# A change to a kernel

A Trainium2 kernel in raw Bass. Each change is traced through the code before it is run; then its result is given, and at the end why.

## The inputs

From the reference program:

~~~python
D_MODEL = 1024
BATCH = 1
SEQ = 256
DEPTH = 2
N_MIXERS = 2
HEAD_DIM = 64
N_HEADS = D_MODEL // HEAD_DIM
N_RWKV = (DEPTH + 1) // 2
N_MOBA = DEPTH // 2
DECAY_LORA = max(32, int(round(1.8 * D_MODEL ** 0.5 / 32)) * 32)
AAA_LORA = max(32, int(round(1.8 * D_MODEL ** 0.5 / 32)) * 32)
GATE_LORA = max(32, int(round(0.6 * D_MODEL ** 0.8 / 32)) * 32)
GN_EPS = HEAD_DIM * 1e-5
MOBA_BLOCK = 256
MOBA_TOPK = 3
Q_CHUNK = 128
ROPE_THETA = 10000.0
D_FF = -(-8 * D_MODEL // (3 * 256)) * 256
ALPHA = (2 * DEPTH) ** 0.25
BETA = (8 * DEPTH) ** -0.25
LN_EPS = 1e-5
DEPTH_2 = 1
N_MEM = 256
D_MIX = D_MODEL
ML_HEADS = 4
ML_DH = D_MIX // 2 // ML_HEADS
ML_W = ML_HEADS * ML_DH
ML_CHUNK = 64
CONV_W = 4
FX_HEADS = 8
FX_DH = (D_MIX - ML_W) // FX_HEADS
FX_W = FX_HEADS * FX_DH
Q_BLOCK = 128
X_HEADS = 4
X_DH = D_MODEL // X_HEADS
D_FF_2 = 4 * D_MODEL
EPS = 1e-6
IN_SIZES = (2 * ML_W, ML_W, ML_W, ML_HEADS, ML_HEADS, FX_W, FX_W, FX_W, FX_HEADS)
def setup_inputs(seed=0):
    out = dict(first_inputs(seed))
    for name, value in second_inputs(seed + 1).items():
        if name != "x":
            out[name + "_2"] = value
    return out
def setup_inputs(seed=0):
    import zlib
    import numpy as np
    out = dict(_drawn_inputs(seed))
    spreads = {}
    factors = {'rwkv_w1': 7.351,
     'rwkv_w2': 7.217,
     'rwkv_a0': 5.047,
     'rwkv_k_k': 7.266,
     'rwkv_k_a': 4.284,
     'rwkv_gn_g': 4.895,
     'rwkv_gn_b': 7.794,
     'ml_conv_b_2': 8.0,
     'ml_b_i_2': 64.0,
     'ml_b_f_2': 31.176,
     'fx_b_f_2': 26.648,
     'ln_x_2': 5.053,
     'ln_mem_2': 3.577}
    for name, (base, spread) in spreads.items():
        noise = np.random.default_rng([zlib.crc32(name.encode()), seed]).standard_normal(out[name].shape)
        drawn = base * np.exp(spread * noise) if base else spread * noise
        out[name] = __import__('jax').numpy.asarray(drawn.astype(out[name].dtype))
    for name, factor in factors.items():
        out[name] = (out[name] * factor).astype(out[name].dtype)
    return out
~~~

## The kernel

This version passes the check below. Parts that the changes do not touch are left out, as marked.

~~~python
from contextlib import ExitStack
import numpy as np
import concourse.bass as bass
from concourse import mybir
F32 = mybir.dt.float32
F32R = mybir.dt.float32r
ALU = mybir.AluOpType
ACT = mybir.ActivationFunctionType
AX_X = mybir.AxisListType.X
P = 128
T = 256
TT = T // P
# ... lines 13 to 29 left out
HB = 64
NL = 6
def constants():
# ... lines 33 to 35 left out
    c["ident"] = i == j
# ... lines 37 to 39 left out
    ih, jh = i % HB, np.arange(HB)[None, :]
    for n in range(NL):
        s = 1 << n
        c[f"level{n}"] = (ih // (2 * s) == jh // (2 * s)) & (ih // s < jh // s)
# ... lines 44 to 104 left out
CONST_SETS = {
    "base": ["ident", "causal"],
    "rwkv": ["headones", "strict", "incl"] + [f"level{n}" for n in range(NL)] + ["ident_h", "reset", "headsel"],
# ... lines 108 to 110 left out
    at, out = 0, {}
# ... lines 112 to 123 left out
def build(nc, d, out, upto=99):
    plan, first = weight_plan()
    n_slabs = len(plan)
    with ExitStack() as ctx:
# ... lines 128 to 131 left out
        ps = ctx.enter_context(nc.psum_tensor("ps", [P, 8, 512], F32))
# ... lines 133 to 151 left out
        ident = base_c[:, 0:P]
        causal = base_c[:, P:4 * P]
        with ExitStack() as a_rw:
# ... lines 155 to 176 left out
            with ExitStack() as a:
                dd_m = [sb(f"dd_{n}", [P, TT, 2, 4, HB], where=a) for n in ("a", "b")]
                nt_m, w_m = (sb(n, [P, TT, 4, HB], where=a) for n in ("nt_m", "w_m"))
                off_m = [sb(f"off_{n}", [HB, TT, 4, HB], where=a) for n in ("a", "b")]
# ... lines 181 to 352 left out
        def level_banks(t, at):
            return ps[:, 2 + 2 * t:4 + 2 * t, 2 * HB * at:2 * HB * at + 2 * HB].rearrange("p b (h c) -> p b h c", h=2)
        def by_bank(ap):
            return ap.rearrange("p (b h) c -> p b h c", b=2)
# ... lines 357 to 490 left out
        def _(act):
# ... lines 492 to 655 left out
            def chain_step(g, k):
                z = chain_bank(g, k)
                low, high = slice(0, HB), slice(HB, P)
# ... lines 659 to 679 left out
            def take_near(g):
                n = side_at(g, S_NT)
                act.wait_ge(side_ready, n + 1)
                nc.scalar.copy(nt_m[:, :, :, :].rearrange("p t h c -> p (t h c)"), ps[:, side_bank(n), :]).then_inc(side_act, 1)
            def take_turned(g, slot, t):
                act.wait_ge(inv_taken[t], SLOTS * g + slot + 1)
                nc.scalar.copy(by_bank(dd_m[g % 2][:, t, 1]), level_banks(t, 1)).then_inc(turned_taken[t], 1)
# ... lines 687 to 1182 left out
        def _(dve):
# ... lines 1184 to 1259 left out
                    dve.wait_ge(mix_lo_done, 4)
                V.tensor_tensor_scan(flat(cum), rc("reset"), flat(sw[:, k4, :]), 0.0, ALU.mult, ALU.add).then_inc(cum_ready, 1)
            def modified_k(g):
                dve.wait_ge(k_scale_ready, g + 1)
                V.tensor_tensor(kmod[:, :, :], kmod[:, :, :], k_fm[:, 4 * g:4 * g + 4, :], ALU.mult).then_inc(kmod_ready, 1)
            def normalized_k(g, m):
                at = slice(4 * g + 2 * m, 4 * g + 2 * m + 2)
                dve.wait_ge(norm_taken, g + 1)
                link(V.tensor_scalar(norm_k[:, at, :], norm_k[:, at, :], 1e-12, None, ALU.max))
                link(V.reciprocal(norm_k[:, at, :], norm_k[:, at, :]))
                V.scalar_tensor_tensor(kk[:, at, :], k_fm[:, at, :], pcol("rwkv_k_k", 2 * g + m), norm_k[:, at, :],
                                       ALU.mult, ALU.mult).then_inc(kk_ready, 1)
            def a_tilde(g):
                k4 = slice(4 * g, 4 * g + 4)
                dve.wait_ge(exp_done, g + 1)
                dve.wait_ge(kk_ready, 2 * g + 2)
                dve.wait_ge(kmod_ready, g + 1)
                V.scalar_tensor_tensor(k_fm[:, k4, 0], kk[:, k4, 0], -1.0, first_decay[:, :], ALU.mult, ALU.mult)
                V.scalar_tensor_tensor(k_fm[:, k4, 1:P], kk[:, k4, 1:P], -1.0, e_pos[:, :, 0:P - 1],
                                       ALU.mult, ALU.mult).then_inc(a_ready, 1)
            def y_mean(g):
                dve.wait_ge(chain_taken, chain_at(g, C_Y1) + 1)
                link(V.tensor_reduce(ymean[:, :], y_sb[:, :, :], AX_X, ALU.add))
                V.tensor_scalar(ymean[:, :], ymean[:, :], 1.0 / HD, None, ALU.mult).then_inc(ymean_ready, 1)
            def y_variance(g):
                dve.wait_ge(ysq_ready, g + 1)
                V.tensor_reduce(yvar[:, :], y_sq[:, :, :], AX_X, ALU.add).then_inc(yvar_ready, 1)
            def mix_out_low(g, k=S_YT):
                wait_side(dve, side_at(g, k))
                f = slice(0, T) if g < 3 else tok(int(k == S_YU))
                V.tensor_tensor(mix_lo[:, 2 * g:2 * g + 2, f], (y_fm if g < 3 else y_last_fm)[:, :, f], mix_hi[:, 2 * g:2 * g + 2, f].bitcast(F32),
                                ALU.subtract).then_inc(rwkv_lo_done, 1)
            def last_statistics(t):
                at = slice(4 * t, 4 * t + 4)
                y, mean, y2 = y_last[:, at, :], last_mean[:, at], y_last_sq[:, at, :]
                dve.wait_ge(chain_taken, chain_at(3, (C_Y0, C_Y1)[t]) + 1)
                link(V.tensor_reduce(mean, y, AX_X, ALU.add))
                link(V.scalar_tensor_tensor(y, along(mean, HD), -1.0 / HD, y, ALU.mult, ALU.add))
                link(V.tensor_tensor(y2, y, y, ALU.mult))
                V.tensor_reduce(last_var[:, at], y2, AX_X, ALU.add).then_inc(yvar_ready, 1)
            def last_outputs(t):
                at = slice(4 * t, 4 * t + 4)
                y = y_last[:, at, :]
                dve.wait_ge(ysd_ready, 1 + t)
                link(V.reciprocal(last_rs[:, at], last_sd[:, at]))
                link(V.tensor_tensor(y, y, along(last_rs[:, at], HD), ALU.mult))
                dve.wait_ge(bonus_ready, 1)
                flat2 = y.rearrange("p h c -> p (h c)")
                link(V.tensor_tensor(flat2, flat2, e_neg[:, 2 * t:2 * t + 2, :].rearrange("p a c -> p (a c)"), ALU.mult))
                V.tensor_tensor(flat2, flat2, e_pos[:, 2 * t:2 * t + 2, :].rearrange("p a c -> p (a c)"), ALU.add)\
                 .then_inc(y_ready, 1)
            def take_scores(g):
                dd = dd_m[g % 2]
                n = side_at(g, S_AB)
                dve.wait_ge(side_ready, n + 1)
                V.tensor_tensor(dd[:, :, 0, :, :], ps[:, side_bank(n), :].rearrange("p (t h c) -> p t h c", t=TT, h=4),
                                rc("level0").unsqueeze(1).unsqueeze(1).broadcast_to([P, TT, 4, HB]), ALU.mult).then_inc(side_dve, 1)
                wait_side(dve, n)
                for t in range(TT):
                    four = dd[:, t, 0, :, :]
                    V.tensor_tensor(four, four, over(rc("ident_h"), 4), ALU.add).then_inc(near_taken[t], 1)
            def take_pair(g, k):
                t, n = int(k in (S_BA1, S_KA1)), side_at(g, k)
                for q in range(2):
                    dve.wait_ge(side_ready, n + q + 1)
                    z = ps[:, side_bank(n + q), :].rearrange("p (h s c) -> p h s c", h=2, s=2)
                    at = slice(2 * q, 2 * q + 2)
                    if k in (S_BA0, S_BA1):
                        V.tensor_copy(off_m[g % 2][:, t, at, :], z[0:HB, :, 0, HB:P])
                        ins = V.tensor_tensor(rb[:, g % 2, t, at, :], z[:, :, 1, :], over(rc("incl"), 2), ALU.mult)
                    else:
                        flat2 = z.rearrange("p h s c -> p h (s c)")
                        ins = V.tensor_tensor(akrk_m[g % 2][:, t, at, :, :].rearrange("p h s c -> p h (s c)"), flat2,
                                              over(rc("strict", 0, 2 * P), 2), ALU.mult)
                    ins.then_inc(side_dve, 1)
            def take_half_level(g, slot):
                n, dd = slot // 2 + 1, dd_m[g % 2]
                for t in range(TT):
                    dve.wait_ge(inv_ready[t], SLOTS * g + slot + 1)
                    if slot % 2 == 0:
# ... lines 1340 to 1346 stand in the diff
                V.tensor_tensor(g2_lo[:, :], g2, g2_hi[:, :].bitcast(F32), ALU.subtract)
                low = g2b_s[2 * LORA_B:GB, :]
                V.tensor_tensor(low, g2b[2 * LORA_B:GB], low.bitcast(F32), ALU.subtract).then_inc(gate_lo_done, 1)
            def lo_quarter(i, q):
                at = slice(512 * q, 512 * q + 512)
                dve.wait_ge(hi_done, i + 1)
                ins = V.tensor_tensor(slab_lo(i)[:, at], w_raw[:, i % RAW, at], slab_hi(i)[:, at].bitcast(F32), ALU.subtract)
                if q == 3:
                    ins.then_inc(lo_done, 1)
            decays(0)
            for m in range(2):
                normalized_k(0, m)
            modified_k(0)
            lo(8)
            a_tilde(0)
            lo(9)
            for m in range(2):
                normalized_k(1, m)
            lo(10)
            take_scores(0)
            for m in range(2):
                normalized_k(2, m)
            for g in range(4):
                for slot in range(SLOTS):
                    if slot == SLOTS - 1 and g < 3:
                        take_scores(g + 1)
                    take_half_level(g, slot)
                    if g and slot == 4:
                        gate_low(g - 1)
                    if (g, slot - slot % 4) in LO_QUARTERS:
                        lo_quarter(LO_QUARTERS[g, slot - slot % 4], slot % 4)
                    if g == 0 and slot in (7, 8):
                        normalized_k(3, slot - 7)
                    elif (g, slot) == (1, 6):
                        dve.wait_ge(kk_ready, 8)
                    for n, k in side_steps(g, slot):
                        if k in PAIRS:
                            take_pair(n, k)
                    if g and slot == 5:
                        y_mean(g - 1)
                    elif slot == 5:
                        dve.wait_ge(sig_hi_done, 1)
                        V.tensor_tensor(sig_lo[:, :], sig_g, sig_hi[:, :].bitcast(F32), ALU.subtract)
                        V.tensor_tensor(sig_b[LORA_B:2 * LORA_B, :], sig_g2, sig_b[0:LORA_B, :].bitcast(F32), ALU.subtract)\
                         .then_inc(sig_lo_done, 1)
                    if slot == 4 and g > 1:
                        mix_out_low(g - 2)
                    if g < 3:
                        if slot == 0:
                            decays(g + 1)
                        elif slot == 1:
                            modified_k(g + 1)
                        elif slot == 4:
                            a_tilde(g + 1)
                    if g and slot == 8:
                        y_variance(g - 1)
            gate_low(3)
            lo(first["rwkv_o"] + WS)
            last_statistics(0)
            last_outputs(0)
            mix_out_low(2)
            last_statistics(1)
            mix_out_low(3)
            last_outputs(1)
            lo(first["rwkv_o"] + 1 + WS)
            mix_out_low(3, S_YU)
            def after(i, r=0, per=0):
                lo(refill(i), r, per)
            def add_product(src, scale, t, n, last_slab, product, base=0):
                if t and n:
                    dve.wait_ge(slab_done, last_slab + 1)
                else:
                    dve.wait_ge(bank_done, 3 * (product - 1) + 2 * t + n + 1)
                at = src[:, t, 512 * n:512 * n + 512]
                if product == 7:
                    return V.scalar_tensor_tensor(at, ps[:, base + 2 * t + n, :], rstd[:, t:t + 1], at, ALU.mult, ALU.add)
                return V.scalar_tensor_tensor(at, at, scale, ps[:, base + 2 * t + n, :], ALU.mult, ALU.add)
            def half_statistics(t, n):
                return V.bn_stats(stats[:, t, n, :], x_tm[:, t, 512 * n:512 * n + 512])
            def mean_variance(t):
# ... lines 1427 to 1659 left out
            V.tensor_tensor(sel[:, :], ident[:, 0:12], ident[:, 32:RS], ALU.add).then_inc(sel_set, 1)
# ... lines 1661 to 1737 left out
            def rows(u, n):
# ... lines 1739 to 1749 left out
            for j in range(4):
                rows(j, j)
# ... lines 1752 to 1776 left out
            rows(0, 4)
            after(memory_slab(1))
            rows(1, 5)
            rows(2, 6)
# ... lines 1781 to 1785 left out
            rows(3, 7)
# ... lines 1787 to 1801 left out
            rows(0, 8)
            after(memory_slab(4))
            rows(1, 9)
            out_low(O_FX, se_o, slice(4, 6))
            for b in range(2):
# ... lines 1807 to 1811 left out
                if b == 0:
                    rows(2, 10)
                out_low(O_FX + 1 + b, se_o, slice(2 * b, 2 * b + 2))
            rows(3, 11)
# ... lines 1816 to 1858 left out
        def _(pe):
# ... lines 1860 to 1913 left out
            mm = nc.tensor.matmul
            fence = chain(pe, pe_step)
            def warm(z, n):
                for _ in range(n):
                    mm(z[:, 0:P], ident, ident, start=True, stop=True)
            pe.wait_ge(blank_set, 1)
            pe.wait_ge(xt_loaded[0], 16)
            for _ in range(12):
                mm(ps[:, 7, 0:P], av[:, 0, :], av[:, 0, :], start=True, stop=True)
# ... lines 1923 to 1930 left out
            for k in range(KT):
                for n, w in enumerate((w1, a1)):
                    last = mm(ps[LORA * n:LORA * n + LORA, 4, 0:T], w[:, k, :], mixed[:, n, k, :], start=k == 0, stop=k == KT - 1)
# ... lines 1934 to 1945 left out
            def halves_of(h):
                return slice(HB * h, HB * h + HB)
            def side_step(g, k):
# ... lines 1949 to 1951 left out
                if k == S_BON:
                    pe.wait_ge(prep_ready, g + 1)
                    for t in range(TT):
                        for m in range(2):
                            last = mm(z[:, 4 * t + 2 * m:4 * t + 2 * m + 2], kk[:, 4 * g + 2 * m + t, :], rk_sel[:, 2 * g + m, :],
                                      start=True, stop=True)
                elif k == S_BK:
                    pe.wait_ge(prep_ready, g + 1)
                    for s, src in ((0, b_t), (1, k_t)):
                        for m in range(2):
                            last = nc.tensor.transpose(z[:, P * (2 * s + m):P * (2 * s + m) + P], src[:, 2 * m, :], ident)
                elif k == S_G:
                    pe.wait_ge(sig_lo_done, 1)
                    pe.wait_ge(gate_lo_done, g + 1)
                    for t in range(TT):
                        three(z[:, T * t:T * t + T], sig_hi[:, tok(t)], sig_lo[:, tok(t)], g2_hi[:, :], g2_lo[:, :], True, False)
                        last = mm(z[:, T * t:T * t + T], sig_b[:, tok(t)], g2b_s[:, :], start=False, stop=True)
                elif k in PAIRS:
                    t, src = int(k in (S_BA1, S_KA1)), b_t if k in (S_BA0, S_BA1) else k_t
                    both = (z, free_side(n + 1))
                    c0 = HB if k in (S_BA0, S_BA1) else 0
                    for m in range(2):
                        for q in range(2):
                            f = slice(HD * q, HD * q + HD)
                            last = mm(both[q][:, T * m + c0:T * m + T], src[f, 2 * m + t, :],
# ... lines 1977 to 1979 left out
                else:
                    pe.wait_ge(y_ready, g + 1 + (k == S_YU))
                    y2 = (y_sb if g < 3 else y_last)[:, :, :].rearrange("p (t h) c -> p t (h c)", t=TT)
                    for m in range(2):
                        for t in range(TT) if g < 3 else (int(k == S_YU),):
                            last = nc.tensor.transpose(z[:, T * m + P * t:T * m + P * t + P], y2[:, t, P * m:P * m + P], ident)
                last.then_inc(side_ready, 1)
            def decay_and_rate(g):
                both = [ps[:, n, :] for n in RATE_BANKS[g]]
                for m in range(2):
                    for q, z in enumerate(both):
                        f = slice(LORA * q, LORA * q + LORA)
                        last = mm(z[:, T * m:T * m + T], wa2[f, 256 * g + P * m:256 * g + P * m + P], lora_wa[f, :],
# ... lines 1993 to 1995 left out
            def key_norm(g):
                pe.wait_ge(kk2_ready, g + 1)
                mm(ps[:, NORM_BANK[g], :], rc("headones"), k_squared[:, 4 * g:4 * g + 4, :].rearrange("p a b -> p (a b)"),
                   start=True, stop=True).then_inc(norm_ready, 1)
            def near_scores(g):
# ... lines 2001 to 2005 left out
                for phase in range(2):
                    for t in range(TT):
                        for m in range(2):
                            for hf in range(2):
                                for z, q in ((ab, phase), (nt, 1 - phase)):
                                    f, s = slice(HD * q, HD * q + HD), 2 * q + m
                                    at = slice(256 * t + HB * s, 256 * t + HB * s + HB)
                                    b_h, a_h = b_t[f, 2 * m + t, halves_of(hf)], ar[f, 2 * g + m, t, 0, halves_of(hf)]
                                    if z is ab:
                                        ab_last = mm(z[halves_of(hf), at], b_h, a_h, start=True, stop=True)
                                    else:
                                        nt_last = mm(z[halves_of(hf), at], a_h, b_h, start=True, stop=True)
# ... lines 2018 to 2021 left out
            def from_state(g, part, z, last_of_half):
                for m in range(2):
# ... lines 2024 to 2027 left out
                    for f in (halves_of(0), halves_of(1)):
                        last = mm(z[f, P * m:P * m + P], ar[:, 2 * g + m, 1, part, f],
# ... lines 2030 to 2032 left out
            def chain_step(g, k):
                z = chain_bank(g, k)
                dd, rb_g, akrk_g, off_g = dd_m[g % 2], rb[:, g % 2], akrk_m[g % 2], off_m[g % 2]
                v = lambda t, h: v_tm[:, t, 256 * g + HD * h:256 * g + HD * h + HD]
                t = int(k in (C_U1, C_SA1, C_V1, C_SB1))
                both = (halves_of(0), halves_of(1))
                if k in (C_U0, C_U1):
                    for s, h in enumerate(HEADS):
                        for f in both:
                            last = mm(z[f, HD * h:HD * h + HD], akrk_g[:, t, s, 0, f], v(t, h), start=s == 0,
# ... lines 2043 to 2045 left out
                elif k in (C_SA0, C_SA1, C_SB0, C_SB1):
                    half = halves_of(int(k in (C_SB0, C_SB1)))
                    pe.wait_ge(chain_taken, chain_at(g, k))
                    pe.wait_ge(inv_taken[t], SLOTS * (g + 1))
                    for s, h in enumerate(HEADS):
                        last = mm(z[half, HD * h:HD * h + HD], dd[half, t, 0, s, :], u_m[half, HD * h:HD * h + HD],
                                  start=True, stop=True)
                elif k in (C_V0, C_V1):
                    pe.wait_ge(chain_taken, chain_at(g, k))
                    for s, h in enumerate(HEADS):
                        last = mm(z[HB:P, HD * h:HD * h + HD], off_g[:, t, s, :], sa_m[0:HB, t, HD * h:HD * h + HD],
                                  start=False, stop=s == 3)
                elif k == C_ST:
                    pe.wait_ge(chain_taken, chain_at(g, k))
                    for h in range(4):
                        q, m = head(h)
                        o = z[q, HD * m:HD * m + HD]
                        mm(o, bk_tm[:, 0, m, q], sa_m[:, 0, HD * h:HD * h + HD], start=True, stop=False)
                        last = mm(o, bk_tm[:, 1, m, q], v(0, h), start=False, stop=True)
                else:
                    t = int(k == C_Y1)
                    for s, h in enumerate(HEADS):
                        for f in both:
                            last = mm(z[f, HD * h:HD * h + HD], akrk_g[:, t, s, 1, f], v(t, h), start=s == 0, stop=False)
                    if t:
                        last = from_state(g, 1, z, False)
                    pe.wait_ge(chain_taken, chain_at(g, (C_SB0, C_SB1)[t]) + 1)
                    for s, h in enumerate(HEADS):
                        for f in both:
                            at = slice(HD * h, HD * h + HD)
                            last = mm(z[f, at], rb_g[:, t, s, f], sa_m[:, t, at], start=False, stop=s == 3)
                last.then_inc(chain_ready, 1)
            pe.wait_ge(mix_lo_done, 3)
            for i in range(4, 8):
                pe.wait_ge(proj_taken, i - 3)
                if i == 6:
                    pe.wait_ge(rate_taken, 8)
                wide_fm(i, rx_hi, rx_lo, i % 4)
                if i == 4:
                    pe.wait_ge(lora1_out, 1)
                    pe.wait_ge(lora2_loaded, 32)
                    pe.wait_ge(consts_loaded, 32)
                    decay_and_rate(0)
                    pe.wait_ge(proj_taken, 4)
                    decay_and_rate(1)
                    pe.wait_ge(proj_taken, 5)
                    decay_and_rate(2)
                    pe.wait_ge(mixed_ready, 7)
                    pe.wait_ge(gate1_loaded, 16)
                    for lo_c, hi_c, at in ((0, P, 0), (P, GLORA, T)):
                        for k in range(KT):
                            last = mm(ps[0:hi_c - lo_c, 5, at:at + T], g1[:, k, lo_c:hi_c], mixed[:, 1, k, :],
                                      start=k == 0, stop=k == KT - 1)
                    last.then_inc(lora1_mm, 1)
                    pe.wait_ge(rate_taken, 2)
                    key_norm(0)
                    pe.wait_ge(rate_taken, 4)
                    decay_and_rate(3)
                elif i == 7:
                    key_norm(1)
                    key_norm(2)
            pe.wait_ge(mix_lo_done, 4)
            pe.wait_ge(proj_taken, 7)
            wide_tm(8, mix_hi, mix_lo, v_bank(8))
            pe.wait_ge(lora1_out, 2)
            key_norm(3)
            pe.wait_ge(norm_taken, 2)
            near_scores(0)
            pe.wait_ge(proj_taken, 8)
            wide_tm(9, mix_hi, mix_lo, v_bank(9))
            pe.wait_ge(norm_taken, 4)
            pe.wait_ge(proj_taken, 10)
            def v_part(n):
                i, t, k = 10 + n // (TT * KT), n // KT % TT, n % KT
                if t == 0 and k == 0:
                    wait_slab(pe, i)
                wh, wl = wview(slab_hi(i), "wide"), wview(slab_lo(i), "wide")
                last = three(ps[:, v_bank(i), T * t:T * t + T], mix_hi[:, k, tok(t)], mix_lo[:, k, tok(t)], wh[:, k, :], wl[:, k, :],
                             k == 0, k == KT - 1)
                if t and k == KT - 1:
                    last.then_inc(slab_done, 1)
            def value_parts(slot, t):
                n0 = 2 * sum(V_PARTS[:slot]) + t * V_PARTS[slot]
                for part in range(n0, n0 + V_PARTS[slot]):
                    v_part(part)
            for g in range(4):
                for slot in range(SLOTS):
                    n, dd = slot // 2 + 1, dd_m[g % 2]
                    links = chain_steps(g, slot)
                    for t in range(TT):
                        if slot == 0:
                            pe.wait_ge(near_taken[t], g + 1)
                            wait_side(pe, side_at(g, S_NT))
                            if g:
                                pe.wait_ge(inv_taken[t], SLOTS * g)
                        else:
# ... lines 2142 to 2158 stand in the diff
                    if (g, slot) == (1, 0):
                        pe.wait_ge(proj_taken, 12)
                    for step in links[0:1]:
                        chain_step(*step)
                    for m, k in side_steps(g, slot):
                        side_step(m, k)
                    for step in links[1:2]:
                        chain_step(*step)
                    if g == 0:
                        value_parts(slot, 1)
                    if slot == NEAR_SLOT and g < 3:
                        near_scores(g + 1)
            def out_unit(i, t, n):
                wait_slab(pe, first["rwkv_o"] + i)
                wh, wl = (wview(z(first["rwkv_o"] + i), "tall") for z in (slab_hi, slab_lo))
                f, c = tok(t), slice(512 * n, 512 * n + 512)
                for k in range(2):
                    last = three(ps[:, 2 + 2 * t + n, :], mix_hi[:, 2 * i + k, f], mix_lo[:, 2 * i + k, f], wh[:, k, c], wl[:, k, c],
                                 i == 0 and k == 0, i == 3 and k == 1)
                if t and n:
                    last.then_inc(slab_done, 1)
                elif i == 3:
                    last.then_inc(bank_done, 1)
            units = [(i, t, n) for i in range(3) for t in range(TT) for n in range(2)]
            side_step(3, S_BK)
            chain_step(3, C_U0)
            for t in range(TT):
                pe.wait_ge(inv_taken[t], SLOTS * 4)
            pe.wait_ge(rwkv_lo_done, 2)
            for k, unit in zip((C_SA0, C_V0, C_SB0, C_ST, C_Y0, C_U1, C_SA1), units):
                out_unit(*unit)
                chain_step(3, k)
            side_step(3, S_G)
            out_unit(*units[7])
            chain_step(3, C_V1)
            side_step(2, S_YT)
            chain_step(3, C_SB1)
            warm(free_side(side_at(3, S_YT)), 7)
            pe.wait_ge(rwkv_lo_done, 3)
            out_unit(*units[8])
            chain_step(3, C_Y1)
            side_step(3, S_YT)
            for unit in units[9:]:
                out_unit(*unit)
            for t in range(TT):
                if t:
                    side_step(3, S_YU)
                    warm(ps[:, side_bank(side_at(3, S_YT)), :], 4)
                pe.wait_ge(rwkv_lo_done, 4 + t)
                for n in range(2):
                    out_unit(3, t, n)
            def transposed(q, t, ks):
                n, src = FM_NORMS.index(q), x_tm if q in (6, 7) else xn
                for k in ks:
                    if t == 0 and k == 0:
                        pe.wait_ge(xn0_ready, n + 1)
                    if t and k == 0 and q in BY_PARTS:
                        pe.wait_ge(xn_first, BY_PARTS.index(q) + 1)
                    if t and k == (2 if q in BY_PARTS else 0):
                        pe.wait_ge(xn_dve, n + 1)
                    if t and k == 4:
                        pe.wait_ge(xn_rest, n + 1)
                    at = T * (k % 2) + P * t
                    last = nc.tensor.transpose(ps[:, feature_bank(q, k), at:at + P], src[:, t, P * k:P * k + P], ident)
                    if t:
                        last.then_inc(tr_ready, 1)
            def transposes(q, waits=((0, 0), (0, 0), (0, 0))):
                for t in range(TT):
                    warm(ps[:, waits[t][0], :], waits[t][1])
                    transposed(q, t, range(KT))
                warm(ps[:, waits[2][0], :], waits[2][1])
            def last_two(a, b, hi_a, lo_a, hi_b, lo_b, b_ready, q=None):
                wait_slab(pe, a)
                for n in range(2):
                    tall_unit(a, hi_a, lo_a, False, False, 0, n)
                pe.wait_ge(*b_ready)
                wait_slab(pe, b)
                for n in range(2):
                    tall_unit(b, hi_b, lo_b, False, True, 0, n)
                for n in range(2):
# ... lines 2239 to 2279 left out
            def p_transposes(u, s, kind):
                pe.wait_ge(p_ready, u + 1)
                for n, (c0, tq, tk) in enumerate(BLOCKS[kind]):
                    at = (0 if tk == 0 else (P if kind == "causal" else T)) + P * tq if kind == "full" else P * n
                    last = nc.tensor.transpose(ps[:, 4 + u % 4, at:at + P], s[:, u % 4, c0:c0 + P], ident)
# ... lines 2285 to 2293 left out
            def moba_scores(g):
# ... lines 2295 to 2297 left out
                for t, c0, c1 in CAUSAL:
                    for m in range(2):
                        for h in range(4):
                            f = slice(HD // 2 * h, HD // 2 * h + HD // 2)
                            last = mm(ps[:, 4 + h, c0:c1], ma_q2[f, m, tok(t)], ma_k2[f, m, 0:c1 - c0], start=m == 0, stop=m == 1)
# ... lines 2303 to 2307 left out
            def moba_outputs(g):
# ... lines 2309 to 2311 left out
                for m in range(2):
                    pe.wait_ge(pt_taken, 4 * g + 2 * m + 2)
                    for t in range(TT):
                        for h in (2 * m, 2 * m + 1):
                            last = mm(ps[head(h)[0], bank, T * m + P * t:T * m + T], ma_vv[:, g % 2, t, HD * h:HD * h + HD],
# ... lines 2317 to 2370 left out
            def gate_columns():
                pe.wait_ge(gate_rows, 1)
                for t in range(TT):
                    last = nc.tensor.transpose(ps[:, 3, HD * t:HD * t + HD], gst[:, tok(t)], ident[0:HD, 0:HD])
# ... lines 2375 to 2382 left out
            def row(n):
# ... lines 2384 to 2389 left out
                mm(ps[:, 3, 0:T], gsel[:, n, :], gi_s if n < 4 else gst_s, start=True, stop=True).then_inc(row_ready, 1)
            for name, n, kind in (("ml_qk", 4, wide_fm), ("ml_v", 2, wide_tm), ("ml_o", 2, wide_tm),
                                  ("fx_qk", 4, wide_fm), ("fx_v", 2, wide_tm)):
                for j in range(n):
# ... lines 2394 to 2396 left out
                    if name == "ml_qk" and j == 2:
                        pe.wait_ge(factor_spread, 1)
                        for t in range(TT):
                            last = nc.tensor.transpose(ps[:, 5, P * t:P * t + P], factor_wide[:, t, :], ident)
# ... lines 2401 to 2406 left out
            def fx_scores(g):
# ... lines 2408 to 2410 left out
                for m in range(2):
                    for t, c0, c1 in CAUSAL:
                        for h in (2 * m, 2 * m + 1):
                            q = head(h)[0]
                            last = mm(ps[:, 4 + h, c0:c1], fx_q[q, 2 * g + m, tok(t)], fx_k[q, 2 * g + m, 0:c1 - c0],
# ... lines 2416 to 2421 left out
            def fx_outputs(g):
                for m in range(2):
                    pe.wait_ge(pt_taken, U_FX + 4 * g + 2 * m + 2)
                    for t in range(TT):
                        for h in (2 * m, 2 * m + 1):
                            at = slice(256 * g + HD * h, 256 * g + HD * h + HD)
                            last = mm(ps[head(h)[0], 4, T * m + P * t:T * m + T], fx_v[:, t, at], se_p[:, h, T * t:T + P * t],
                                      start=t == 0, stop=t == 1)
                last.then_inc(o_ready, 1)
            def ml_transposes():
                pe.wait_ge(ml_ready, 1)
                for b in range(2):
                    for m in range(2):
                        for t in range(TT):
                            last = nc.tensor.transpose(ps[:, b, T * m + P * t:T * m + P * t + P],
                                                       ml_y[:, 4 * t + 2 * b + m, :], ident)
# ... lines 2438 to 2440 left out
            for u in range(4):
                for t, c0, c1 in CAUSAL:
                    last = mm(ps[:, 4 + u, c0:c1], conv_out[:, u, tok(t)], conv_out[:, 4 + u, 0:c1 - c0], start=True, stop=True)
# ... lines 2444 to 2452 left out
            for t in range(TT):
                for u in range(4):
# ... lines 2455 to 2457 left out
                    last = mm(o, se_p[:, u, P * t:P * t + P], v(0), start=True, stop=not t)
                    if t:
                        last = mm(o, se_p[:, u, T:T + P], v(1), start=False, stop=True)
# ... lines 2461 to 2501 left out
            def cross_scores(u):
                pe.wait_ge(p_taken, P_FIRST["x_q"] + u + 1)
                for t in range(TT):
                    for k in range(2):
                        last = mm(ps[:, 4 + u, T * t:T * t + T], xq_fm[:, 2 * u + k, tok(t)], xk_fm[:, 2 * u + k, 0:T],
                                  start=k == 0, stop=k == 1)
                last.then_inc(scores_ready, 1)
            def cross_outputs(u):
                pe.wait_ge(pt_taken, U_X + u + 1)
                for m in range(2):
                    for tk in range(TT):
                        last = mm(ps[:, 4 + u, T * m:T * m + T], gain[:, tk, T * u + P * m:T * u + P * m + P],
# ... lines 2514 to 2594 left out
~~~

## The check

Each version is built for the chip and then run in the instruction-level simulator with its race detector on. The run must end, and the outputs must be finite and agree with the reference within bounds. A version can fail by a data race, a semaphore race, a deadlock, NaN or inf, wrong values, a read of memory that it has not written, or a refusal by the build. The simulator fills memory that was never written with NaN and refuses most reads of bytes that still belong to an earlier tile.

## Change 1, to the kernel above

~~~diff
--- before.py
+++ after.py
@@ -1340,7 +1340,7 @@
                         mask = rc(f"level{n}").unsqueeze(1).unsqueeze(1).broadcast_to([P, 2, 2, HB])
                         V.tensor_tensor(by_bank(w_m[:, t]), level_banks(t, 0), mask, ALU.mult).then_inc(inv_taken[t], 1)
                     else:
-                        d = by_bank(dd[:, t, 0])
+                        d = dd[:, t, 0].rearrange("p (b a) c -> p a b c", a=2)
                         V.tensor_tensor(d, level_banks(t, 0), d, ALU.add).then_inc(inv_taken[t], 1)
             def gate_low(g):
                 dve.wait_ge(gate_hi_done, g + 1)
@@ -2142,17 +2142,22 @@
                             pe.wait_ge(inv_taken[t], SLOTS * g + slot)
                         if slot % 2:
                             pe.wait_ge(turned_taken[t], (NL - 1) * g + n)
-                        blocks = [(h, f, halves_of(f), halves_of(f if h < 2 else 1 - f)) for j in range(2) for h in (j, j + 2)
-                                  for f in range(2)]
-                        level = lambda h, rows, at: ps[rows, 2 + 2 * t + h // 2, 2 * HB * at + HB * (h % 2):2 * HB * at + HB * (h % 2) + HB]
+                        blocks = [(2 * j + (f ^ x), f, halves_of(f), halves_of(f ^ x)) for j in range(2) for x in range(2) for f in range(2)]
+                        level = lambda rows, b, at: ps[rows, 2 + 2 * t + b // 2, 2 * HB * at + HB * (b % 2):2 * HB * at + HB * (b % 2) + HB]
+                        crossed = lambda h, f: 2 * f + h // 2
                         if slot % 2 == 0:
                             for h, f, here, there in blocks:
-                                mm(level(h, there, 0), nt_m[here, t, h], dd[here, t, 0, h], start=True, stop=True)
-                            for h, f, here, there in blocks:
-                                last = mm(level(h, there, 1), dd[here, t, 0, h], ident[here, here], start=True, stop=True)
+                                mm(level(there, crossed(h, f), 0), nt_m[here, t, h], dd[here, t, 0, h], start=True, stop=True)
+                            for j in range(2):
+                                for f in range(2):
+                                    here = halves_of(f)
+                                    last = nc.tensor.transpose(level(slice(0, P), 2 * f + j, 1),
+                                                               dd[here, t, 0, 2 * j:2 * j + 2, :].rearrange("p h c -> p (h c)"),
+                                                               ident[here, here])
                         else:
                             for h, f, here, there in blocks:
-                                last = mm(level(h, here, 0), dd[there, t, 1, h], w_m[there, t, h], start=True, stop=True)
+                                last = mm(level(here, 2 * (h % 2) + h // 2, 0), dd[there, t, 1, crossed(h, f)], w_m[there, t, crossed(h, f)],
+                                          start=True, stop=True)
                         last.then_inc(inv_ready[t], 1)
                         if g == 0 and t == 0:
                             value_parts(slot, 0)
~~~

### Trace

1. The hunks in order.
   - DVE, `take_half_level`, odd slots: the view `d` of `dd[:, t, 0]` becomes `"p (b a) c -> p a b c"` with a=2. The instruction still reads `level_banks(t, 0)` and increments `inv_taken[t]`.
   - PE, `blocks`: tuples are now (2j+(f^x), f, half f, half f^x).
   - PE, `level`: now takes (rows, b, at), in PSUM banks 2+2t+b//2, columns 128·at+64·(b%2). `crossed(h, f)` = 2f+h//2 is new.
   - PE, even slots: eight products go to `at`=0. Eight identity matmuls become four `nc.tensor.transpose` calls, 64 by 128, to `at`=1.
   - PE, odd slots: eight products with `dd[there, t, 1, crossed]` and `w_m[there, t, crossed]`.
   - Semaphores, waits and buffer shapes are not altered.

2. Does `blocks` cover each (h, f) once? For j=0, x=0 it gives (h,f) = (0,0), (1,1). For x=1, f=0 gives h=1 and f=1 gives h=0. With j=1 the same follows for heads 2 and 3. All eight pairs appear, with `here` = half f and `there` = half (h%2), since h%2 = f^x. Complete.

3. Where do the even products land? `mm(level(there, crossed(h, f), 0), nt_m[here, t, h], dd[here, t, 0, h], ...)`. For t=0:
   - (0,0): rows 0-63, b=0, bank 2, columns 0-63.
   - (1,1): rows 64-127, b=2, bank 3, columns 0-63.
   - (1,0): rows 64-127, bank 2, columns 0-63.
   - (0,1): rows 0-63, bank 3, columns 0-63.
   - (2,0): rows 0-63, b=1, bank 2, columns 64-127.
   - (3,1): rows 64-127, b=3, bank 3, columns 64-127.

   The target is (half h%2, bank f, column block h//2), one to one, so nothing is overwritten. For t=1 the banks are 4 and 5. Both operands lie on `here`, with K=64 and M=64.

4. Does DVE pick these up under the index that PE later uses? `level_banks(t, 0)` is [p, bank, column block, c], and `by_bank(w_m[:, t])` puts (bank, block) at index 2·bank+block = 2f+h//2 = `crossed(h, f)`. So `w_m[half h%2, t, crossed(h,f)]` holds the product for (h,f). Partition halves are now keyed by head parity, so the mask matters: `ih, jh = i % HB, ...` makes each level mask identical on both halves and it is broadcast over the four blocks. The masking stays right.

5. Do the transposes land likewise? The input `dd[here, t, 0, 2j:2j+2, :]` is 64 partitions by (2,64). The last two dims of the tile [P, TT, 2, 4, HB] are adjacent, so "(h c)" merges to 128 columns. The output is [128, 64]: row 64·(h%2)+c, bank 2+2t+f, columns 128+64j. Thus half h%2 at (bank f, block j=h//2) holds the transpose of head h=2j+(h%2). `take_turned` copies `level_banks(t, 1)` into `by_bank(dd_m[g % 2][:, t, 1])`, giving `dd[half h%2, t, 1, crossed(h,f)]`. For f=1, j=1, t=1: b=3, bank 5, columns 192-255, inside the view. The two heads of a pair are not confused.

6. Are the transposes legal? The identity is `ident[here, here]`, 64 by 64; for f=1 that is partitions 64-127 and columns 64-127, a diagonal block, since `c["ident"] = i == j`. Its partitions agree with the input's. `gate_columns` has the same form at base 0, `ident[0:HD, 0:HD]` into 128 rows. Start partition 64 with 128 output rows matches the operands of `take_pair`'s matmuls, `src[f, 2 * m + t, :]` columns into `both[q][:, ...]`. The Trainium skill's TensorE page ties row tiles to start partitions 0/32/64/96 and the output start to the column tile; 64 and 0 fit. ps is F32, and ident already multiplied dd in the old matmul. The declaration by `sb` is left out, but fp32 is what these expressions work in. Legal as printed.

7. Do the odd products give the right value and place? `dd[there, t, 1, crossed(h, f)]` transposed is D of (h,f) again, and `w_m[there, t, crossed(h, f)]` is W of (h,f), so the result is D·W. It goes to rows half f, b = 2·(h%2)+h//2. Trips:
   - (0,0): b=0, bank 2, block 0.
   - (1,1): b=2, bank 3, block 0.
   - (3,0): there = half 1, b=3, bank 3, block 1.
   - (2,1): there = half 0, b=1, bank 2, block 1.

   One to one: the bank is h%2, the block h//2. The new `d` has (b a) = h with b outer, so `d[p, a, b]` is head 2b+a. Against [p, bank, block] that gives a=h%2 and b=h//2. Head 1 is bank 3, block 0; d[p,1,0] is head 1. Head 2 is bank 2, block 1; d[p,0,1] is head 2. So dd plane 0 stays in its plain index order, as the next even slot and the chain's `dd[half, t, 0, s, :]` expect.

8. Is the new `d` fit for DVE? Shape [128,2,2,64], steps 64, 128 and 1 in the free dims, equal for output and second input. Only one input is in PSUM. The in-place update has identical patterns. Fine.

9. Can two row tiles now meet in one bank? The Trainium skill's PSUM page forbids simultaneous TensorE writes from different row tiles to one bank × quadrant. Even slots: row tile f writes only bank 2+2t+f, products and transposes alike. The transposes cover all four quadrants, but of that bank only. Odd slots: the operands start at half h%2 and the bank is 2+2t+(h%2), so bank 2+2t again takes row tile 0 only and bank 3+2t row tile 1 only. The mapping also agrees between slots. No collision arises.

10. Do the start flags or a transpose's clearing harm a partial sum? The level products are all `start=True, stop=True`; nothing in these banks accumulates across them. `first_mm` clears bits of a bank, not data. The old code wrote both banks and all quadrants with `start=True`, so no new zero region is touched. `v_bank` and `chain_bank` are left out, but the banks affected are unchanged. Closed.

11. Is the handshake kept? `last` in even slots is the f=1, j=1 transpose; the same skill page states that matmuls start and complete in program order, so its `inv_ready[t]` increment covers the products and earlier transposes. One increment per slot and t remains. Slot 0: DVE waits SLOTS·g+1, then increments `inv_taken[t]`; `take_turned` waits that same count before it reads the same banks, so DVE and ACT are apart. PE at slot 1 waits `inv_taken[t]` to SLOTS·g+1 and `turned_taken[t]` to (NL-1)·g+1. A middle slot 4 uses n=3 the same way, and the last, odd slot n=5 gives 5(g+1). Counts are untouched.

12. Write-after-read on `w_m` and `dd[...,1]`: all blocks of t are rewritten only after `inv_ready` for the following even slot, which follows the odd reads on PE. The permutation stays inside the same t and the same planes. The new loop names j and f feed no later expression before being reassigned: `n` is not rebound in them, and `level` and `crossed` are called at once.

13. Weighing: the riskiest new access is the odd sum into the permuted `d`. The line `"p (b a) c -> p a b c"` matches b = 2·(h%2)+h//2 exactly. The second risk, row tiles sharing a bank, closes by the bank being the row half in both slot kinds. No fault was found; the forecast is a pass, with a small remainder for a builder restriction on a transpose based at partition 64.

Verdict before the run: it passes the check (chance of passing: 92 in 100).

### Result

The version passed the check. It also gave the right result on a Trainium2 chip.

## Why change 1 passed

A near version failed with a data race:

~~~text
PsumBankConflict: PSUM bank conflict (core 0): PE WRITE(ps) and the earlier PE WRITE(ps) both use PSUM bank 2, partitions 0-31, and nothing orders them: the earlier instruction is PE instruction #613 and engine PE is only synchronized with PE instructions through #588. PSUM collision: two Tensor Engine matmuls from different row tiles (stationary operands at SBUF partitions 0 and 64, tiling mode 64x64) write the same PSUM bank quadrant (partitions 0-63 and 0-63) without ordering. The PE array runs different row tiles of one tiling mode concurrently; on trn2 this is NRT error 1004 (PSUM_COLLISION) at 4 or more fp32 columns per matmul and silently wrong sums at 1-2 columns.
[cut]
~~~

From that version to this one:

~~~diff
--- before.py
+++ after.py
@@ -1341,5 +1341,5 @@
                         V.tensor_tensor(by_bank(w_m[:, t]), level_banks(t, 0), mask, ALU.mult).then_inc(inv_taken[t], 1)
                     else:
-                        d = by_bank(dd[:, t, 0])
+                        d = dd[:, t, 0].rearrange("p (b a) c -> p a b c", a=2)
                         V.tensor_tensor(d, level_banks(t, 0), d, ALU.add).then_inc(inv_taken[t], 1)
             def gate_low(g):
@@ -2157,5 +2157,5 @@
                         else:
                             for h, f, here, there in blocks:
-                                last = mm(level(here, h, 0), dd[there, t, 1, crossed(h, f)], w_m[there, t, crossed(h, f)],
+                                last = mm(level(here, 2 * (h % 2) + h // 2, 0), dd[there, t, 1, crossed(h, f)], w_m[there, t, crossed(h, f)],
                                           start=True, stop=True)
                         last.then_inc(inv_ready[t], 1)
~~~

The place most likely to break is PSUM bank sharing between PE row tiles in the odd slots. The operands `dd[there, t, 1, crossed(h, f)]` and `w_m[there, t, crossed(h, f)]` start at partition 0 or 64 by h%2. The index `2 * (h % 2) + h // 2` makes the bank 2+2t+h%2, so each bank takes one row tile. Even slots keep the same rule: row tile f writes only bank 2+2t+f.

The near version wrote `level(here, h, 0)`, bank 2+2t+h//2. With t=0, f=0, heads 0 and 1 both write bank 2, partitions 0-63, from stationary operands at 0 and 64. That is the pair of tiles the message describes; which loop trip is #613 is not printed.

The deciding rule stands in the message and in the PSUM page: different row tiles of one tiling mode must not write one bank quadrant unordered. The kernel before the change also used bank h//2, but its `f if h < 2 else 1 - f` gave each bank's halves different row tiles, hence different quadrants.

The new `d`, `"p (b a) c -> p a b c"`, reads bank a, block b into index 2b+a, so the sum returns to the plain index order of dd. This version also ran right on the chip.

The trace in hindsight. The forecast was right. Step 9 decided it: odd bank 2+2t+h%2, one row tile per bank; step 8 and step 7 close the matching `d`. Two false steps. Step 6 says "`take_pair`'s matmuls", but `take_pair` is a DVE routine with none; the `both[q][:, ...]` products are in PE's `side_step`, under `k in PAIRS`. Its legality conclusion stands. Step 11 says slot 4 uses n=3 "the same way" as slot 1, but the `turned_taken[t]` wait stands under `if slot % 2`, so even slot 4 waits only for `inv_taken[t]`; n=3 is waited for at slot 5. The counts are still unaltered. Steps 6, 10 and 11 lean on left-out lines: the `sb` declaration, `v_bank` and `chain_bank`, the value of SLOTS and the call of `take_turned`. The result settles the doubt about the transpose based at partition 64, in simulator and on the chip.

To carry over. When matmul outputs of half-array row tiles are remapped across PSUM banks, list for each bank and quadrant the start partition of the stationary operand, and check that the consumer's view inverts the same mapping.
